# A change to a kernel

A Trainium2 kernel in raw Bass. Each change is traced through the code before it is run; then its result is given, and at the end why.

## The inputs

From the reference program:

~~~python
D_MODEL = 1024
BATCH = 1
SEQ = 512
DEPTH = 2
N_MIXERS = 2
N_SSD_LAYERS = (DEPTH + 1) // 2
N_ATTN_LAYERS = DEPTH // 2
SSD_EXPAND = 2
SSD_D_INNER = SSD_EXPAND * D_MODEL
SSD_HEADDIM = 64
SSD_HEADS = SSD_D_INNER // SSD_HEADDIM
SSD_D_STATE = 128
SSD_GROUPS = 8
SSD_HPG = SSD_HEADS // SSD_GROUPS
SSD_CONV = 5
SSD_CHUNK = 128
SSD_GN = SSD_GROUPS * SSD_D_STATE
SSD_CONV_DIM = SSD_D_INNER + 2 * SSD_GN
SSD_IN_DIM = SSD_D_INNER + SSD_CONV_DIM + 2 * SSD_HEADS
ATTN_HEADS = 8
ATTN_HEAD_DIM = 64
ATTN_V_HEAD = 2 * ATTN_HEAD_DIM
ATTN_QK_DIM = ATTN_HEADS * 2 * ATTN_HEAD_DIM
ATTN_V_DIM = ATTN_HEADS * ATTN_V_HEAD
ATTN_IN_DIM = 2 * ATTN_QK_DIM + 2 * ATTN_V_DIM
Q_BLOCK = 128
REL_BUCKETS = 32
REL_MAX_DIST = 128
RMS_EPS = 1e-6
kernel_name = "bidir_hybrid_ssd_diffattn_trunk"
_drawn_inputs = setup_inputs
def setup_inputs(seed: int = 0) -> dict:
    key = jax.random.key(seed)
    ks = jax.random.split(key, 20)
    f32 = jnp.float32
    nrm = lambda k, shape, scale: jax.random.normal(k, shape, f32) * scale
    NS, NA = N_SSD_LAYERS, N_ATTN_LAYERS
    x = jax.random.normal(ks[0], (BATCH, SEQ, D_MODEL), f32)
    norm_w = 1.0 + nrm(ks[1], (DEPTH, D_MODEL), 0.1)
    ssd_w_in = nrm(ks[2], (NS, D_MODEL, SSD_IN_DIM), D_MODEL ** -0.5)
    ssd_conv_w = nrm(ks[3], (NS, SSD_CONV, SSD_CONV_DIM), SSD_CONV ** -0.5)
    ssd_conv_b = nrm(ks[4], (NS, SSD_CONV_DIM), 0.02)
    dt0 = jnp.exp(jax.random.uniform(ks[5], (NS, 2, SSD_HEADS), f32)
                  * (math.log(0.1) - math.log(0.001)) + math.log(0.001))
    ssd_dt_bias = dt0 + jnp.log(-jnp.expm1(-dt0))
    ssd_a_log = jnp.log(jax.random.uniform(ks[6], (NS, 2, SSD_HEADS), f32, 1.0, 16.0))
    ssd_d = 1.0 + nrm(ks[7], (NS, SSD_HEADS), 0.1)
    ssd_norm_w = 1.0 + nrm(ks[8], (NS, SSD_D_INNER), 0.1)
    ssd_w_out = nrm(ks[9], (NS, SSD_D_INNER, D_MODEL), SSD_D_INNER ** -0.5)
    attn_w_in = nrm(ks[10], (NA, D_MODEL, ATTN_IN_DIM), D_MODEL ** -0.5)
    attn_q_norm = 1.0 + nrm(ks[11], (NA, ATTN_HEAD_DIM), 0.1)
    attn_k_norm = 1.0 + nrm(ks[12], (NA, ATTN_HEAD_DIM), 0.1)
    attn_lambda = nrm(ks[13], (NA, 4, ATTN_HEAD_DIM), 0.1)
    attn_subln = 1.0 + nrm(ks[14], (NA, ATTN_V_HEAD), 0.1)
    attn_w_out = nrm(ks[15], (NA, ATTN_V_DIM, D_MODEL), ATTN_V_DIM ** -0.5)
    rel_bias = nrm(ks[16], (REL_BUCKETS, ATTN_HEADS), 0.5)
    return {"x": x, "norm_w": norm_w,
            "ssd_w_in": ssd_w_in, "ssd_conv_w": ssd_conv_w, "ssd_conv_b": ssd_conv_b,
            "ssd_dt_bias": ssd_dt_bias, "ssd_a_log": ssd_a_log, "ssd_d": ssd_d,
            "ssd_norm_w": ssd_norm_w, "ssd_w_out": ssd_w_out,
            "attn_w_in": attn_w_in, "attn_q_norm": attn_q_norm, "attn_k_norm": attn_k_norm,
            "attn_lambda": attn_lambda, "attn_subln": attn_subln, "attn_w_out": attn_w_out,
            "rel_bias": rel_bias}
def setup_inputs(seed=0):
    import zlib
    import numpy as np
    out = dict(_drawn_inputs(seed))
    spreads = {}
    factors = {'attn_q_norm': 3.129, 'attn_k_norm': 3.475, 'attn_lambda': 8.0}
    for name, (base, spread) in spreads.items():
        noise = np.random.default_rng([zlib.crc32(name.encode()), seed]).standard_normal(out[name].shape)
        drawn = base * np.exp(spread * noise) if base else spread * noise
        out[name] = __import__('jax').numpy.asarray(drawn.astype(out[name].dtype))
    for name, factor in factors.items():
        out[name] = (out[name] * factor).astype(out[name].dtype)
    return out
~~~

## The kernel

This version passes the check below. Parts that the changes do not touch are left out, as marked.

~~~python
import math
from contextlib import ExitStack
from typing import NamedTuple
import numpy as np
import concourse.bass as bass
from concourse import mybir
F32 = mybir.dt.float32
F32R = mybir.dt.float32r
ALU = mybir.AluOpType
ACT = mybir.ActivationFunctionType
AXX = mybir.AxisListType.X
ds = bass.ds
P = 128
L = 512
NC = L // P
# ... lines 16 to 18 left out
RING = 4
AHEAD = 3
HEADS, HD, N = 32, 64, 128
GROUPS = 8
HPG = HEADS // GROUPS
GW = HPG * HD
DI = HEADS * HD
COL_X, COL_B, COL_C, COL_DT = DI, 2 * DI, 2 * DI + GROUPS * N, 2 * DI + 2 * GROUPS * N
TAPS = 5
CT = (DI + 2 * GROUPS * N) // P
GT = DI // P
SLOTS = 6
UNITS_SSD = GROUPS * SLOTS
UNITS_O1 = 2 * (DI // (2 * P))
AH = 8
SEG = 128
UPH = KT // 2
U_O1 = UNITS_SSD
U_AT = U_O1 + UNITS_O1
# ... lines 38 to 43 stand in the diff
PC_W, PC_B, PC_NS, PC_N0, PC_N1, PC_D = 0, TAPS * CT, TAPS * CT + CT, TAPS * CT + CT + GT, \
    TAPS * CT + CT + GT + KT, TAPS * CT + CT + GT + 2 * KT
PC_END = PC_D + GT
class Unit(NamedTuple):
    m: object
    per: int
    c: int
    def plus(self, n):
        return Unit(self.m, self.per, self.c + n)
    @property
# ... lines 54 to 66 left out
def fixed(u):
    return Unit(0, RING, u)
# ... lines 69 to 77 left out
def build(nc, x, norm_w, ssd_w_in, ssd_conv_w, ssd_conv_b, ssd_dt_bias, ssd_a_log, ssd_d,
# ... lines 79 to 81 left out
    with stack:
        def sb(name, shape, dt=F32, where=stack):
            return where.enter_context(nc.sbuf_tensor(name, shape, dt))
        def sem(name):
            return stack.enter_context(nc.semaphore(name))
        w_raw = sb("w_raw", [P, RING, 1024])
        w_hi = sb("w_hi", [P, RING, 1024], F32R)
        w_lo = sb("w_lo", [P, RING, 1024], F32R)
# ... lines 90 to 121 left out
        bias_fill = sb("bias_fill", [AH, 2 * L + BUCKETS], F32, ssd)
        ssd.close()
        att = ExitStack()
        oT_hi = sb("oT_hi", [P, AH, L], F32R, att)
        oT_lo = sb("oT_lo", [P, AH, L], F32R, att)
        h = sb("h", [P, NC, D], F32, att)
        qkvz = sb("qkvz", [P, NC, 4 * SEG], F32, att)
        qk_sq = sb("qk_sq", [P, NC, 2 * SEG], F32, att)
        qT_hi = sb("qT_hi", [P, 2, L], F32R, att)
        qT_lo = sb("qT_lo", [P, 2, L], F32R, att)
        v_hi = sb("v_hi", [P, 2, NC, SEG], F32R, att)
        v_lo = sb("v_lo", [P, 2, NC, SEG], F32R, att)
        gate = sb("gate", [P, 2, NC, SEG], F32, att)
        ztan = sb("ztan", [P, NC, SEG], F32, att)
        wbias = sb("wbias", [P, 2, BW], F32, att)
        sbias = sb("sbias", [P, 2, L], F32, att)
        ex = sb("ex", [P, 2, L], F32, att)
        am = sb("am", [P, 2, L], F32, att)
        aT_hi = sb("aT_hi", [P, NC, L], F32R, att)
        aT_lo = sb("aT_lo", [P, NC, L], F32R, att)
        o_nat = sb("o_nat", [P, NC, SEG], F32, att)
        o_sq = sb("o_sq", [P, NC, SEG], F32, att)
# ... lines 144 to 151 stand in the diff
        bias_rows = nc.dram_tensor("bias_rows", (AH, 2 * L), F32).ap()
        x_in = [sem(f"x_in{i}") for i in range(NC)]
        par_in, par_in_p, bc_in, dtw_in, rel_in = sem("par_in"), sem("par_in_p"), sem("bc_in"), sem("dtw_in"), sem("rel_in")
        consts, par_fix, par_t, par_done = sem("consts"), sem("par_fix"), sem("par_t"), sem("par_done")
        ss_done, ms_done, rstd_done, hn_nat, hn_half = (
            sem("ss_done"), sem("ms_done"), sem("rstd_done"), sem("hn_nat"), sem("hn_half"))
        hn_t, hn_hi_done, hn_done = sem("hn_t"), sem("hn_hi_done"), sem("hn_done")
        dtw_hi, dtw_lo, dt_mm = sem("dtw_hi"), sem("dtw_lo"), sem("dt_mm")
        dt_sb, dt_t = sem("dt_sb"), sem("dt_t")
        sp_v, sp_a = sem("sp_v"), sem("sp_a")
        acs_mm, acs_sb, acs_t, rows_sb, rows_out = (sem("acs_mm"), sem("acs_sb"), sem("acs_t"),
                                                    sem("rows_sb"), sem("rows_out"))
        bias_f, bias_out = sem("bias_f"), sem("bias_out")
        raw_in = [sem(f"raw_in{i}") for i in range(RING)]
        hi_done, lo_done, unit_done = sem("hi_done"), sem("lo_done"), sem("unit_done")
        evac, conv_done, tan_done, silu_done = sem("evac"), sem("conv_done"), sem("tan_done"), sem("silu_done")
        tr_done, x_nat_in, rows_in, mask_done, exp_done, m_done = (
            sem("tr_done"), sem("x_nat_in"), sem("rows_in"), sem("mask_done"), sem("exp_done"), sem("m_done"))
        xdec_done, st_done, prev0_in, prev_done, diag_done, off_done = (
            sem("xdec_done"), sem("st_done"), sem("prev0_in"), sem("prev_done"), sem("diag_done"), sem("off_done"))
        erows_sb, erows_out, edec_in, off_used, g_done, sq_in, sq_done = (
            sem("erows_sb"), sem("erows_out"), sem("edec_in"), sem("off_used"), sem("g_done"), sem("sq_in"),
            sem("sq_done"))
        gs_hi, gs_done, ssq_mm, ssq_sb, rstdy, xres_in, h_half = (
            sem("gs_hi"), sem("gs_done"), sem("ssq_mm"), sem("ssq_sb"), sem("rstdy"), sem("xres_in"), sem("h_half"))
        att_in, att_consts = sem("att_in"), sem("att_consts")
        h_ss, h_ms, h_rstd, hT_done, hT_hi, hT_lo = (
            sem("h_ss"), sem("h_ms"), sem("h_rstd"), sem("hT_done"), sem("hT_hi"), sem("hT_lo"))
        bias_in = [sem(f"bias_in{i}") for i in range(2)]
        qkvz_in, qk_sqd, qk_ms, qk_rs, qk_ready, tqk_done, qk_hi, qk_lo = (
            sem("qkvz_in"), sem("qk_sqd"), sem("qk_ms"), sem("qk_rs"), sem("qk_ready"), sem("tqk_done"),
            sem("qk_hi"), sem("qk_lo"))
        v_hi_done, v_lo_done, ztan_done, gate_done = (
            sem("v_hi_done"), sem("v_lo_done"), sem("ztan_done"), sem("gate_done"))
        s_done, smax, e_done, a_done, t_done, at_hi, at_lo, pv_done = (
            sem("s_done"), sem("smax"), sem("e_done"), sem("a_done"), sem("t_done"), sem("at_hi"),
            sem("at_lo"), sem("pv_done"))
        o_copied, o_back = sem("o_copied"), sem("o_back")
        o_sqd, o_ms, o_rs, og_done, ot_done, ot_hi, ot_lo = (
# ... lines 191 to 196 stand in the diff
                self.eng, self.s, self.n, self.off = eng, s, 0, 0
            def __call__(self, ins):
                self.n += 1
                ins.then_inc(self.s, 1)
                self.eng.wait_ge(self.s, self.off + self.n)
            def enter(self, m, per):
                self.first, self.per, self.off = self.n, per, m * per
            def leave(self, trips):
                assert self.n - self.first == self.per, self.n - self.first
# ... lines 206 to 233 left out
        def flat3(t):
            return (t if isinstance(t, bass.AP) else t[:, :, :]).rearrange("p c n -> p (c n)")
# ... lines 236 to 241 left out
        def state_banks(g):
            return (4, 6, 7) if isinstance(g, int) and g == GROUPS - 1 else (4, 2, 3)
        def off_part(g, n):
            if isinstance(g, int) and g == GROUPS - 1:
# ... lines 246 to 251 left out
        oT_hi_flat = oT_hi[:, :, :].rearrange("p t n -> p (t n)")
        oT_lo_flat = oT_lo[:, :, :].rearrange("p t n -> p (t n)")
        def after(eng, s, n):
            if not (isinstance(n, int) and n <= 0):
                eng.wait_ge(s, n)
        def load_rows(queue, g):
            after(queue, diag_done, g * 4)
            if isinstance(g, int) and g == 0:
# ... lines 260 to 265 left out
        def _(sp):
            def free_raw(u):
                after(sp, lo_done, u.plus(1 - RING).u)
            def ssd_loads(m, half, slots=range(SLOTS)):
                it = m * 2 + 1 + half
                for slot in slots:
                    col = (it * GW + (slot * P - GW), it * GW + (slot * P - GW), it * GW + COL_X,
# ... lines 273 to 275 left out
                    sp.dma_start(w_raw_k[u.slot], win[:, :, ds(col, P)]).then_inc(raw_in[u.slot], 16)
# ... lines 277 to 292 left out
            def out_load(u, src, hf, kp):
                free_raw(u)
                for ks in ((0, 1),) if u.c < U_AT else ((0,), (1,)):
                    sp.dma_start(w_raw_2[u.slot][:, ks[0]:ks[-1] + 1, :],
                                 src[:, 2 * kp + ks[0]:2 * kp + ks[-1] + 1, hf * 512:hf * 512 + 512])\
                        .then_inc(raw_in[u.slot], 16)
            for n in range(UNITS_O1):
# ... lines 300 to 303 left out
                out_load(fixed(U_O1 + n), wout, *divmod(n, UNITS_O1 // 2))
# ... lines 305 to 311 left out
            def load_bias(m, half):
                after(sp, smax, m * (2 * NC) + (half - 1) * NC)
                src = bass.AP(tensor=bias_rows.tensor, offset=m * (4 * L) + half * 2 * L, ap=[[1, P], [1, BW]])
                sp.dma_start(wbias[:, half, :], src).then_inc(bias_in[half], 16)
            def head_loads(m, half):
                if not (isinstance(m, int) and m < 0):
                    load_bias(m, half)
                for p in range(UPH):
                    u = head_unit(m, half, p)
                    free_raw(u)
                    for kk in range(2):
                        sp.dma_start(w_raw_2[u.slot][:, kk, :].rearrange("p (s n) -> p s n", s=4),
                                     awin[:, 2 * p + kk, :, ds((m * 2 + 2 + half) * SEG, SEG)])\
# ... lines 325 to 333 left out
            for n in range(UPH * 2):
                if n % UPH == 0:
                    load_bias(3, n // UPH)
                out_load(fixed(U_O2 + n), awout, *O2_UNITS[n])
            for hf in range(2):
                for c in range(NC):
                    sp.wait_ge(res_done, hf * NC + c + 1)
                    sp.dma_start(out_rows[:, c, hf * 512:hf * 512 + 512],
                                 out_sb[:, c, hf * 512:hf * 512 + 512]).then_inc(out_done, 16)
            sp.wait_ge(out_done, 16 * 2 * NC)
        @block.gpsimd
        def _(pool):
# ... lines 346 to 370 left out
            def split_lo(u):
                s = u.slot
                pool.wait_ge(hi_done, u.u + 1)
                nc.gpsimd.tensor_tensor(w_lo[:, s, :], w_raw[:, s, :], f32(w_hi[:, s, :]), ALU.subtract)\
                    .then_inc(lo_done, 1)
            pool.wait_ge(dtw_hi, 1)
            nc.gpsimd.tensor_tensor(w_lo[:, 3, 0:512], w_raw[:, 3, 0:512], f32(w_hi[:, 3, 0:512]),
                                    ALU.subtract).then_inc(dtw_lo, 1)
            for n in range(AHEAD):
                split_lo(fixed(n))
            def bias_table():
                pool.wait_ge(rel_in, 16)
                for a, b, k in bucket_runs():
                    a, b = 2 * L - 1 - b, 2 * L - 1 - a
                    last = nc.gpsimd.tensor_copy(f_rows[:, a:b], relb[:, k:k + 1].to_broadcast([AH, b - a]))
# ... lines 386 to 398 left out
            def mask_rows(g, heads):
                pool.wait_ge(rows_in, g * 32 + 32)
                for r in heads:
                    pair_ = rows[:, r::HPG, :].rearrange("p d (c n) -> p d c n", c=NC)
                    nc.gpsimd.tensor_tensor(pair_, pair_, below[:, :, :].unsqueeze(2).to_broadcast([P, 2, NC, P]),
                                            ALU.add).then_inc(mask_done, 1)
            def squares(g):
                for j in range(2):
                    pool.wait_ge(sq_in, g * 2 + j + 1)
                    nc.gpsimd.tensor_tensor(sq_acc[:, :], sq_acc[:, :], sq[:, j, :], ALU.add).then_inc(sq_done, 1)
                    pool.wait_ge(sq_done, g * 2 + j + 1)
            def ssd_iteration(m, half, slots=range(SLOTS), scan=True):
                last_g = isinstance(m, int) and m * 2 + half == GROUPS - 1
                for slot in range(SLOTS):
                    if slot == 0 and last_g:
                        scale_x_dec(GROUPS - 1)
                    if slot in slots:
                        split_lo(ssd_unit(m, half, slot).plus(AHEAD))
                    if scan and slot == 0 and not last_g:
                        if isinstance(m, int) and m * 2 + half == 0:
# ... lines 419 to 422 left out
                    if scan and slot == 2 and not (isinstance(m, int) and m * 2 + half == 0):
# ... lines 424 to 432 left out
            for n in range(UNITS_O1):
                split_lo(fixed(U_O1 + n + AHEAD))
# ... lines 435 to 442 left out
            def head_norm_squares(a):
                pool.wait_ge(qkvz_in, a * NC + NC)
                nc.gpsimd.tensor_tensor(qk_sq[:, :, :], qkvz[:, :, 0:2 * SEG], qkvz[:, :, 0:2 * SEG],
                                        ALU.mult).then_inc(qk_sqd, 1)
            def stage_ops(m, half, s, has):
                it = m * 2 + 2 + half
                if s == 1:
                    if has(1):
                        pool.wait_ge(qk_ms, it)
                        power(stat[:, 16:32], stat[:, 0:16], 4 * NC).then_inc(qk_rs, 1)
                par_ = (half + 1) % 2
                if s == 2:
                    if has(3):
                        pool.wait_ge(o_ms, it - 2)
                        power(stat[:, 52:56], stat[:, 48:52], NC).then_inc(o_rs, 1)
                    if has(1):
# ... lines 459 to 475 stand in the diff
            with pool.Fori(1, 3) as m:
                head_iteration(m, 0)
# ... lines 478 to 484 stand in the diff
            def split_hi(u):
                s = u.slot
                act.wait_ge(raw_in[s], u.loaded)
                after(act, unit_done, u.plus(1 - RING).u)
                if isinstance(u.m, int) and u.u == 3:
                    act.wait_ge(dt_mm, 1)
                nc.scalar.copy(w_hi[:, s, :], w_raw[:, s, :]).then_inc(hi_done, 1)
            for dst, src in par_rows[:3]:
                act.dma_start(dst, src).then_inc(par_in, 16)
# ... lines 494 to 504 left out
            nc.scalar.copy(w_hi[:, 3, 0:512], w_raw[:, 3, 0:512]).then_inc(dtw_hi, 1)
            act.wait_ge(rstd_done, NC)
            nc.scalar.mul(xs[:, NC - 1, 512:D], xs[:, NC - 1, 512:D], small[:, 7 + NC:8 + NC]).then_inc(hn_half, 1)
            split_hi(fixed(0))
# ... lines 509 to 513 left out
            for n in range(1, AHEAD):
                split_hi(fixed(n))
# ... lines 516 to 521 left out
            def evacuate(m, half, slot):
# ... lines 523 to 525 left out
                act.wait_ge(unit_done, u.u + 1)
# ... lines 527 to 545 left out
            def scan_ops(g, slot, half):
                if slot == 0:
                    after(act, diag_done, g * 4)
                    for i in range(2):
                        act.wait_ge(tr_done, g * 4 + i + 1)
                        nc.scalar.copy(x_nat[:, 2 * i:2 * i + 2, :].rearrange("p c w -> p (c w)"),
                                       bank[2 + i][:, :]).then_inc(x_nat_in, 1)
                last_g = isinstance(g, int) and g == GROUPS - 1
                if slot == 1 and not last_g:
                    copy_b(g)
                if slot == 2:
                    act.wait_ge(st_done, g * 3 + 1)
                    after(act, off_done, g * 4)
                    nc.scalar.copy(pair(0), bank[state_banks(g)[0]][:, :]).then_inc(prev0_in, 1)
                first = isinstance(g, int) and g == 0
# ... lines 561 to 563 left out
            def load_decay(g):
                after(act, g_done, g * 2)
                if isinstance(g, int) and g == 0:
# ... lines 567 to 570 left out
            def copy_b(g):
                act.wait_ge(tr_done, g * 4 + 3)
                after(act, st_done, g * 3)
                nc.scalar.copy(B_nat[:, :, :].rearrange("p c w -> p (c w)"), bank[4][:, :])\
                    .then_inc(x_nat_in, 1)
            def exps(g, r):
                act.wait_ge(mask_done, g * HPG + r + 1)
                for d in range(2):
                    for c in range(NC):
                        part = rows[:, d * HPG + r, c * P:(c + 1) * P]
                        ins = nc.scalar.activation(part, part, ACT.Exp, bias=da[:, c, d, ds(g * HPG + r, 1)])
# ... lines 582 to 586 left out
            def gated_hi(t):
                if t == 0:
                    act.wait_ge(unit_done, UNITS_SSD)
                act.wait_ge(g_done, t + 1)
                after(act, gs_done, t - KT + 1)
                dst = hn_hi[:, t, :] if t < KT else oT_hi[:, t - KT, :]
                nc.scalar.activation(dst, gT[:, t, :], ACT.Copy,
                                     scale=par[:, PC_NS + t:PC_NS + t + 1]).then_inc(gs_hi, 1)
            def ssd_iteration(m, half, slots=range(SLOTS), scan=True):
                last_g = isinstance(m, int) and m * 2 + half == GROUPS - 1
                for slot in range(SLOTS):
                    if slot == 1 and last_g:
                        copy_b(GROUPS - 1)
                    if slot in slots:
                        split_hi(ssd_unit(m, half, slot).plus(AHEAD))
# ... lines 602 to 609 left out
                    if scan and slot == 1 and not (isinstance(m, int) and m * 2 + half == 0):
# ... lines 611 to 619 left out
            split_hi(ssd_unit(-1, 1, 2).plus(AHEAD))
# ... lines 621 to 624 left out
            split_hi(ssd_unit(-1, 1, 3).plus(AHEAD))
# ... lines 626 to 630 left out
            split_hi(ssd_unit(-1, 1, 4).plus(AHEAD))
            evacuate(-1, 1, 4)
            act.wait_ge(acs_t, 1)
            nc.scalar.copy(tmp[0:2 * HEADS, :], bank[5][0:2 * HEADS, :]).then_inc(rows_sb, 1)
# ... lines 635 to 650 left out
            for n in range(UNITS_O1):
# ... lines 652 to 655 left out
                split_hi(fixed(U_O1 + n + AHEAD))
                if n == 12:
                    act.wait_ge(unit_done, U_O1 + 12)
                    for k in range(NC):
                        next_hi(k)
            for i in range(2 * NC):
                act.wait_ge(h_half, i + 1)
                hf, c = divmod(i, NC)
                if i:
                    act.wait_ge(h_ss, i)
                nc.scalar.activation(ex[:, 0, :], h[:, c, hf * 512:hf * 512 + 512], ACT.Square,
# ... lines 667 to 670 left out
            nc.scalar.activation(stat[:, 60:62], stat[:, 60:62], ACT.Exp).then_inc(sp_a, 1)
            act.wait_ge(h_rstd, 1)
            def exps(hd, q):
                act.wait_ge(smax, hd * NC + q + 1)
                after(act, a_done, hd * NC + q)
                for j in range(2):
                    nc.scalar.activation(ex[:, j, :], sbias[:, j, :], ACT.Exp, bias=stat[:, 36 + j:37 + j],
                                         accum_out=stat[:, 40 + j:41 + j]).then_inc(e_done, 1)
            def probs_hi(hd, q):
                act.wait_ge(t_done, hd * NC + q + 1)
# ... lines 681 to 686 stand in the diff
                    if has(3):
                        act.wait_ge(pv_done, it - 2)
                        after(act, og_done, it - 3)
                        nc.scalar.copy(o_chan[:, :], bank[7][:, :]).then_inc(o_copied, 1)
                    if has(2):
                        exps(it - 2, 2)
                if s == 1:
                    if has(1):
                        par_ = (half + 1) % 2
                        act.wait_ge(qkvz_in, it * NC)
                        after(act, pv_done, it - 2)
                        nc.scalar.copy(v_hi[:, par_, :, :], qkvz[:, :, 2 * SEG:3 * SEG]).then_inc(v_hi_done, 1)
# ... lines 699 to 709 left out
                if s == 3:
                    if has(1):
                        for j in range(2):
                            act.wait_ge(tqk_done, (it - 1) * 2 + j + 1)
                            after(act, s_done, (it - 1) * 2 * NC)
                            if j == 0:
                                nc.scalar.activation(qT_hi[:, 0, :], bank[4][:, :], ACT.Copy, scale=chan[:, 3:4])\
                                    .then_inc(qk_hi, 1)
                            else:
                                nc.scalar.copy(qT_hi[:, 1, :], bank[5][:, :]).then_inc(qk_hi, 1)
                    if has(2):
                        probs_hi(it - 2, 2)
# ... lines 722 to 729 stand in the diff
                                             scale=chan[:, 2:3]).then_inc(ot_hi, 1)
                if s == 6 and has(1):
                    exps(it - 1, 1)
                if s == 7 and has(0):
                    act.wait_ge(unit_done, it * UPH + (U_AT + UPH))
                    after(act, tqk_done, it * 2)
                    after(act, v_lo_done, it)
                    after(act, gate_done, it)
                    for c in range(NC):
                        nc.scalar.activation(qkvz[:, c, :], bank[c][:, :], ACT.Copy,
                                             scale=small[:, 36 + c:37 + c]).then_inc(qkvz_in, 1)
                if s == 7 and has(1):
                    probs_hi(it - 1, 0)
            def head_iteration(m, half, it=None):
                def has(back):
                    return it is None or 0 <= it - back < AH
                for s in range(8):
# ... lines 747 to 754 stand in the diff
            with act.Fori(1, 3) as m:
                head_iteration(m, 0)
# ... lines 757 to 763 stand in the diff
            V = nc.vector
            def mean_square(c):
                dve.wait_ge(ss_done, c + 1)
                V.tensor_scalar(small[:, 4 + c:5 + c], small[:, c:c + 1], 1.0 / D, EPS, ALU.mult, ALU.add)\
                    .then_inc(ms_done, 1)
            def normalise(c):
                dve.wait_ge(rstd_done, c + 1)
                w = D if c < NC - 1 else 512
                V.tensor_scalar(xs[:, c, 0:w], xs[:, c, 0:w], small[:, 8 + c:9 + c], None, ALU.mult)\
# ... lines 773 to 797 left out
            own(V.tensor_tensor(by_dir(dta), bank[3][:, 0:256].rearrange("p (c n) -> p c n", c=NC),
                                bias64[:, 0, :].unsqueeze(1).to_broadcast([P, NC, 2 * HEADS]), ALU.add))
            V.scalar_tensor_tensor(flat(dtb), flat(dta), -1.0, flat(dta), ALU.mult, ALU.max).then_inc(sp_v, 1)
            dve.wait_ge(sp_a, 2)
            V.tensor_scalar(flat(xdw), flat(dtb), 1.0, None, ALU.add).then_inc(sp_v, 1)
# ... lines 803 to 808 left out
            own(V.scalar_tensor_tensor(flat(dt_), flat(dta), 0.0, flat(eacs), ALU.max, ALU.add))
# ... lines 810 to 813 left out
            def conv(m, half, slot):
# ... lines 815 to 818 left out
                for k in taps:
                    sh = k - TAPS // 2
                    lo, hi = max(0, -sh), L - max(0, sh)
                    ins = V.scalar_tensor_tensor(c_acc[:, p, lo:hi], bank[p][:, lo + sh:hi + sh],
                                                 par[:, ds(t + (PC_W + k * CT), 1)], c_acc[:, p, lo:hi],
                                                 ALU.mult, ALU.add)
# ... lines 825 to 828 left out
            def silu(m, half, slot):
# ... lines 830 to 835 left out
                V.scalar_tensor_tensor(dst, tan, 1.0, arg, ALU.add, ALU.mult).then_inc(silu_done, 1)
            def heads_of(t, c, g):
                return t[:, c, :, ds(g * HPG, HPG)]
            def pair_weights(g, heads):
                for r in heads:
                    dve.wait_ge(exp_done, g * HPG + r + 1)
                    ins = V.tensor_tensor(rows[:, r, :], rows[:, r, :], rows[:, HPG + r, :], ALU.add)
# ... lines 843 to 846 left out
            def scan_ops(g, slot, half):
                if slot == 2:
# ... lines 849 to 851 left out
                    for k in range(2):
# ... lines 853 to 858 left out
                        ins = V.tensor_tensor(pair(k + 1), tmp[:, :], bank[state[k + 1]][:, :], ALU.add)
# ... lines 860 to 862 left out
                last_g = isinstance(g, int) and g == GROUPS - 1
# ... lines 864 to 889 left out
            def within(g, j, half):
                dve.wait_ge(diag_done, g * 4 + 2 * j + 2)
                own(V.scalar_tensor_tensor(bank[6 + j][:, :], xT[:, half, j, :], par[:, ds(g * 2 + (PC_D + j), 1)],
                                           bank[6 + j][:, :], ALU.mult, ALU.add))
            def add_states(g, n, src):
# ... lines 895 to 897 left out
                own(V.tensor_tensor(bank[6 + j][:, cols], bank[6 + j][:, cols], src[:, cols], ALU.add))
# ... lines 899 to 901 left out
            def gated_lo(t):
                dve.wait_ge(gs_hi, t + 1)
                hi, lo = (hn_hi[:, t, :], hn_lo[:, t, :]) if t < KT else (oT_hi[:, t - KT, :], oT_lo[:, t - KT, :])
                V.scalar_tensor_tensor(lo, gT[:, t, :], par[:, PC_NS + t:PC_NS + t + 1], f32(hi),
                                       ALU.mult, ALU.subtract).then_inc(gs_done, 1)
            def ssd_iteration(m, half, slots=range(SLOTS), scan=True):
                for slot in range(SLOTS):
                    last_g = isinstance(m, int) and m * 2 + half == GROUPS - 1
# ... lines 910 to 958 left out
            V.tensor_scalar(small[:, 12:16], bank[4][:, 0:NC], 0.25 / DI, EPS, ALU.mult, ALU.add)\
# ... lines 960 to 966 left out
            for hf in range(2):
                dve.wait_ge(unit_done, U_O1 + (hf + 1) * UNITS_O1 // 2)
                for c in range(NC):
                    part = h[:, c, hf * 512:hf * 512 + 512]
                    V.scalar_tensor_tensor(part, bank[4 * hf + c][:, :], small[:, 16 + c:17 + c], part,
                                           ALU.mult, ALU.add).then_inc(h_half, 1)
                if hf == 0:
# ... lines 974 to 976 left out
            own(V.tensor_tensor(small[:, 28:32], small[:, 20:24], small[:, 24:28], ALU.add))
            V.tensor_scalar(small[:, 32:36], small[:, 28:32], 1.0 / D, EPS, ALU.mult, ALU.add).then_inc(h_ms, 1)
# ... lines 979 to 989 left out
            own(V.tensor_scalar(stat[:, 63:64], stat[:, 62:63], LAM_INIT, None, ALU.add))
            lam = stat[:, 63:64]
            def biased(hd, q, par_):
                w = wbias[:, par_, :]
# ... lines 994 to 997 left out
                for j in range(2):
                    ins = V.tensor_tensor_reduce(
                        out=sbias[:, j, :], in0=bank[4 + j][:, :], in1=w, scale=1.0,
                        scalar=-3.0e38, op0=ALU.add, op1=ALU.max, accum_out=stat[:, 32 + j:33 + j])
                own(ins)
                V.tensor_scalar(stat[:, 36:38], stat[:, 32:34], -1.0, None, ALU.mult).then_inc(smax, 1)
# ... lines 1004 to 1010 left out
            def probs_lo(hd, q):
                dve.wait_ge(at_hi, hd * NC + q + 1)
                V.tensor_tensor(aT_lo[:, :, q * P:(q + 1) * P], by_block(bank[6]),
                                f32(aT_hi[:, :, q * P:(q + 1) * P]), ALU.subtract).then_inc(at_lo, 1)
            def stage_ops(m, half, s, has):
                it = m * 2 + 2 + half
                if s == 0:
                    if has(2):
                        biased(it - 2, 2, half)
                    if has(1):
                        dve.wait_ge(qk_sqd, it)
                        own(V.reduce_sum(stat[:, 64:80], qk_sq[:, :, :].rearrange("p c (s n) -> p (c s) n", n=HD),
                                         axis=AXX))
                        V.tensor_scalar(stat[:, 0:16], stat[:, 64:80], 1.0 / HD, EPS, ALU.mult, ALU.add)\
                            .then_inc(qk_ms, 1)
                if s == 1:
# ... lines 1027 to 1029 left out
                    if has(1):
                        qk = qkvz[:, :, 0:2 * SEG].rearrange("p c (s n) -> p c s n", n=HD)
                        dve.wait_ge(qk_rs, it)
                        dve.wait_ge(qkvz_in, it * NC)
                        V.tensor_tensor(qk, qk, stat[:, 16:32].rearrange("p (c s) -> p c s", c=NC)
                                        .unsqueeze(3).to_broadcast([P, NC, 4, HD]), ALU.mult).then_inc(qk_ready, 1)
                if s == 2:
                    if has(2):
                        biased(it - 2, 3, half)
                    if has(3):
                        dve.wait_ge(o_sqd, it - 2)
                        own(V.reduce_sum(stat[:, 56:60], o_sq[:, :, :], axis=AXX))
                        V.tensor_scalar(stat[:, 48:52], stat[:, 56:60], 1.0 / SEG, EPS, ALU.mult, ALU.add)\
# ... lines 1043 to 1068 left out
                if s == 5:
# ... lines 1070 to 1073 left out
                    if has(3):
                        dve.wait_ge(ot_hi, it - 2)
                        V.scalar_tensor_tensor(oT_lo_flat[:, ds((it - 3) * L, L)], bank[7][:, :], chan[:, 2:3],
                                               f32(oT_hi_flat[:, ds((it - 3) * L, L)]),
                                               ALU.mult, ALU.subtract).then_inc(ot_lo, 1)
                    if has(1):
                        par_ = (half + 1) % 2
                        dve.wait_ge(ztan_done, it)
                        V.scalar_tensor_tensor(gate[:, par_, :, :], ztan[:, :, :], 1.0, qkvz[:, :, 3 * SEG:4 * SEG],
                                               ALU.add, ALU.mult).then_inc(gate_done, 1)
# ... lines 1084 to 1089 left out
            def head_iteration(m, half, it=None):
                def has(back):
                    return it is None or 0 <= it - back < AH
# ... lines 1093 to 1096 left out
            for it in range(4):
                head_iteration(it // 2 - 1, it % 2, it)
            OWN_H = 2 * (4 * (1 + 2) + 2)
            with dve.Fori(1, 3) as m:
                own.enter(m - 1, OWN_H)
                head_iteration(m, 0)
                head_iteration(m, 1)
            own.leave(2)
            for it in range(AH, AH + 3):
                head_iteration(it // 2 - 1, it % 2, it)
# ... lines 1107 to 1114 stand in the diff
            passes = ((0, 0), (0, 1), (1, 0))
            def product(dst, a, b, first, last):
                for n, (i, j) in enumerate(passes):
                    ins = T.matmul(dst, a[i], b[j], start=first and n == 0, stop=last and n == 2)
                return ins
            def col(pair_, k, c):
                return tuple(t[:, k, c * P:(c + 1) * P] for t in pair_)
            hn = (hn_hi, hn_lo)
            pe.wait_ge(consts, 2)
            pe.wait_ge(par_in, 48)
# ... lines 1125 to 1138 left out
            for k in range(KT):
                pe.wait_ge(hn_done, max(k, 2) + 1)
                w = tuple(t[:, 3, k * 2 * HEADS:(k + 1) * 2 * HEADS] for t in (w_hi, w_lo))
                ins = product(bank[2][0:2 * HEADS, :], w, (hn_hi[:, k, :], hn_lo[:, k, :]), k == 0, k == KT - 1)
            ins.then_inc(dt_mm, 1)
            def project(m, half, slot):
# ... lines 1145 to 1147 left out
                for k in range(KT):
                    w = tuple(t[:, u.slot, k * P:(k + 1) * P] for t in (w_hi, w_lo))
                    ins = product(bank[u.c % 2][:, :], w, (hn_hi[:, k, :], hn_lo[:, k, :]), k == 0, k == KT - 1)
                ins.then_inc(unit_done, 1)
            def scan_ops(g, slot, half):
                last_g = isinstance(g, int) and g == GROUPS - 1
# ... lines 1154 to 1162 left out
                if slot == 1:
                    if isinstance(g, int) and g == 0:
# ... lines 1165 to 1208 left out
            def out_half(u, first_bank, kp, last, ready=None):
                for kk in range(2):
                    k = 2 * kp + kk
                    if ready is not None:
                        pe.wait_ge(ready, k + 1)
                    w = tuple(t[:, u.slot, kk * 512:kk * 512 + 512] for t in (w_hi, w_lo))
                    for c in range(NC):
                        ins = product(bank[first_bank + c][:, :], gated(k, c), w, k == 0, last and kk == 1)
                ins.then_inc(unit_done, 1)
            def gated(k, c):
                return col(hn, k, c) if k < KT else col((oT_hi, oT_lo), k - KT, c)
            def out_unit(n):
                hf, kp = divmod(n, UNITS_O1 // 2)
                u = fixed(U_O1 + n)
# ... lines 1223 to 1226 left out
                if hf == 1 and kp == 0:
                    pe.wait_ge(ssq_sb, 1)
                out_half(u, 4 * hf, kp, kp == UNITS_O1 // 2 - 1, ready=gs_done if hf == 0 else None)
# ... lines 1230 to 1233 left out
            def ssd_iteration(m, half, slots=range(SLOTS), scan=True):
                beside = isinstance(m, int) and m * 2 + half == GROUPS - 1
                for slot in range(SLOTS):
                    if slot in slots:
                        project(m, half, slot)
                    elif beside:
# ... lines 1240 to 1279 left out
            def head_unit_part(u, it_free, p, kk):
                if kk == 0:
                    pe.wait_ge(lo_done, u.u + 1)
                k = 2 * p + kk
                w = tuple(t[:, u.slot, kk * 512:kk * 512 + 512] for t in (w_hi, w_lo))
                for c in range(NC):
                    if k == 0:
                        after(pe, qkvz_in, it_free + c + 1)
                    ins = product(bank[c][:, :], col(hn, k, c), w, k == 0, k == KT - 1)
                if kk == 1:
                    ins.then_inc(unit_done, 1)
            def scores(hd, q):
                pe.wait_ge(qk_lo, hd * 2 + 2)
                after(pe, smax, hd * NC + q)
                for j in range(2):
                    rs = slice(j * HD, (j + 1) * HD)
                    a = (qT_hi[rs, 0, q * P:(q + 1) * P], qT_lo[rs, 0, q * P:(q + 1) * P])
                    product(bank[4 + j][:, :], a, (qT_hi[rs, 1, :], qT_lo[rs, 1, :]), True, True)\
                        .then_inc(s_done, 1)
            def probs_t(hd, q):
                pe.wait_ge(a_done, hd * NC + q + 1)
                after(pe, at_lo, hd * NC + q)
# ... lines 1302 to 1304 left out
            def values(hd, par_):
                pe.wait_ge(at_lo, hd * NC + NC)
                pe.wait_ge(v_lo_done, hd + 1)
                after(pe, ot_lo, hd)
                for c in range(NC):
                    ins = product(bank[7][:, :], (v_hi[:, par_, c, :], v_lo[:, par_, c, :]),
                                  (aT_hi[:, c, :], aT_lo[:, c, :]), c == 0, c == NC - 1)
                ins.then_inc(pv_done, 1)
            def stage_ops(m, half, s, has):
# ... lines 1314 to 1327 left out
                if s == 3:
                    if has(1):
                        pe.wait_ge(qk_ready, it)
                        after(pe, smax, (it - 1) * NC)
# ... lines 1332 to 1341 left out
                    probs_t(it - 2, 3)
                if s == 6 and has(1):
                    scores(it - 1, 1)
                if s == 5 and has(3):
                    pe.wait_ge(og_done, it - 2)
                    for c in range(NC):
                        ins = T.transpose(bank[7][:, c * P:(c + 1) * P], o_nat[:, c, :], ident[:, :])
                    ins.then_inc(ot_done, 1)
                if s == 7:
                    if has(2):
                        values(it - 2, pb)
                    if has(1):
                        probs_t(it - 1, 0)
            def out2(n, rows_, kks=(0, 1), done=None):
                hf, kp = O2_UNITS[n]
                u = fixed(U_O2 + n)
                pe.wait_ge(lo_done, u.u + 1)
                for kk in kks:
                    k = 2 * kp + kk
                    pe.wait_ge(ot_lo, k + 1)
                    w = tuple(t[:, u.slot, kk * 512:kk * 512 + 512] for t in (w_hi, w_lo))
                    for c in rows_:
                        ins = product(bank[4 * hf + c][:, :], col((oT_hi, oT_lo), k, c), w, k == 0, k == AH - 1)
                if done is not None:
                    ins.then_inc(done, 1)
            fills = [(AH, s) for s in (0, 1, 2, 4, 6)] + [(AH + 1, 1)]
            def head_iteration(m, half, it=None):
                def has(back):
                    return it is None or 0 <= it - back < AH
                for s in range(8):
                    if it is None or it < AH:
                        if it == 0 and s == 4:
                            pe.wait_ge(hT_lo, KT)
                        head_unit_part(head_unit(m, half, s // 2), (m * 2 + 1 + half) * NC, s // 2, s % 2)
                        if it == 0 and s == 1:
                            pe.wait_ge(h_half, 2 * NC)
                            for k in range(NC, KT):
                                next_t(k)
                    elif (it, s) in fills:
                        k = fills.index((it, s))
                        if k == 0:
                            pe.wait_ge(qkvz_in, AH * NC)
                        out2(k // 2, range(NC), (k % 2,), unit_done if k % 2 else None)
                    stage_ops(m, half, s, has)
                    if it == AH + 1 and s in (3, 4, 5):
                        pe.wait_ge(smax, AH * NC)
                        out2(s, (0, 1))
                    if it == AH + 2 and s in (0, 1, 2):
                        out2(3 + s, (2,))
            for it in range(4):
                head_iteration(it // 2 - 1, it % 2, it)
            with pe.Fori(1, 3) as m:
                head_iteration(m, 0)
                head_iteration(m, 1)
            for it in range(AH, AH + 3):
                head_iteration(it // 2 - 1, it % 2, it)
            pe.wait_ge(ot_lo, AH)
            for n in range(3, 6):
                out2(n, (3,), done=unit_done)
            for n in (6, 7):
                for c in range(NC):
                    out2(n, (c,), done=out_mm)
INPUTS = ["x", "norm_w", "ssd_w_in", "ssd_conv_w", "ssd_conv_b", "ssd_dt_bias", "ssd_a_log", "ssd_d",
          "ssd_norm_w", "ssd_w_out", "attn_w_in", "attn_q_norm", "attn_k_norm", "attn_lambda",
          "attn_subln", "attn_w_out", "rel_bias"]
def kernel(**inputs):
    import numpy as _np
    import concourse.bacc as _bacc
    from concourse import mybir as _mybir
    from concourse.bass_utils import run_bass_kernel_spmd as _run
    nc = _bacc.Bacc("TRN2", target_bir_lowering=False, num_devices=1)
    arrays, args = {}, []
    for name in INPUTS:
        a = _np.ascontiguousarray(inputs[name])
        arrays[f"in_{name}"] = a
# ... lines 1417 to 1421 left out
~~~

## The check

Each version is built for the chip and then run in the instruction-level simulator with its race detector on. The run must end, and the outputs must be finite and agree with the reference within bounds. A version can fail by a data race, a semaphore race, a deadlock, NaN or inf, wrong values, a read of memory that it has not written, or a refusal by the build. The simulator fills memory that was never written with NaN and refuses most reads of bytes that still belong to an earlier tile.

## Change 1, to the kernel above

~~~diff
--- before.py
+++ after.py
@@ -38,6 +38,7 @@
 U_O2 = U_AT + AH * UPH
 U_END = U_O2 + 2 * (AH // 2)
 O2_UNITS = ((0, 0), (0, 1), (0, 2), (1, 0), (1, 1), (1, 2), (0, 3), (1, 3))
+O2_SPLITS = {(AH, 0): 3, (AH, 2): 4, (AH, 4): 5, (AH, 6): 6, (AH + 1, 2): 7}
 LAM_INIT = 0.8 - 0.6 * math.exp(-0.3 * 1)
 BUCKETS, MAX_DIST = 32, 128
 BW = 2 * L - P
@@ -144,8 +145,11 @@
         chan = sb("chan", [P, 4], F32, att)
         lamv = sb("lamv", [P, 4, HD], F32, att)
         stat = sb("stat", [P, 96], F32, att)
+        part3 = sb("part3", [P, L], F32, att)
         att.close()
         out_sb = h
+        partial = (qk_sq[:, 0:2, :].rearrange("p c n -> p (c n)"), qk_sq[:, 2:4, :].rearrange("p c n -> p (c n)"),
+                   wbias[:, 0, 0:L], part3[:, :])
         bank = [stack.enter_context(nc.psum_tensor(f"bank{i}", [P, L], F32)) for i in range(8)]
         acs_rows = nc.dram_tensor("acs_rows", (2 * HEADS, L), F32).ap()
         exp_rows = nc.dram_tensor("exp_rows", (2, HEADS, L), F32).ap()
@@ -191,6 +195,7 @@
             sem("o_sqd"), sem("o_ms"), sem("o_rs"), sem("og_done"), sem("ot_done"),
             sem("ot_hi"), sem("ot_lo"))
         out_mm, res_done, out_done = sem("out_mm"), sem("res_done"), sem("out_done")
+        part_in, part_done = sem("part_in"), sem("part_done")
         own_v, own_a, own_p = sem("own_v"), sem("own_a"), sem("own_p")
         class Own:
             def __init__(self, eng, s):
@@ -459,17 +464,24 @@
                         pool.wait_ge(v_hi_done, it)
                         nc.gpsimd.tensor_tensor(v_lo[:, par_, :, :], qkvz[:, :, 2 * SEG:3 * SEG],
                                                 f32(v_hi[:, par_, :, :]), ALU.subtract).then_inc(v_lo_done, 1)
+            def add_partial():
+                for c in range(NC):
+                    pool.wait_ge(part_in, c + 1)
+                    part = out_sb[:, c, 0:512]
+                    nc.gpsimd.tensor_tensor(part, part, partial[c], ALU.add).then_inc(part_done, 1)
             def head_iteration(m, half, it=None):
                 def has(back):
                     return it is None or 0 <= it - back < AH
                 for s in range(8):
+                    if it == AH + 2 and s == 0:
+                        add_partial()
                     if s == 0 and has(1):
                         head_norm_squares(m * 2 + 1 + half)
                     if s % 2 == 0:
                         if it is None or it < AH:
                             split_lo(head_unit(m, half, s // 2).plus(AHEAD))
-                        elif (it, s) in ((AH, 0), (AH, 2), (AH, 4), (AH + 1, 2)):
-                            split_lo(fixed(U_O2 + (it - AH) * 2 + s // 2 + AHEAD))
+                        elif (it, s) in O2_SPLITS:
+                            split_lo(fixed(U_O2 + O2_SPLITS[it, s]))
                     stage_ops(m, half, s, has)
             for it in range(4):
                 head_iteration(it // 2 - 1, it % 2, it)
@@ -478,7 +490,6 @@
                 head_iteration(m, 1)
             for it in range(AH, AH + 3):
                 head_iteration(it // 2 - 1, it % 2, it)
-            split_lo(fixed(U_END - 1))
         @block.scalar
         def _(act):
             own = Own(act, own_a)
@@ -681,6 +692,10 @@
                 if q == 0:
                     after(act, pv_done, hd)
                 nc.scalar.copy(aT_hi[:, :, q * P:(q + 1) * P], by_block(bank[6])).then_inc(at_hi, 1)
+            def partial_sums(rows_):
+                act.wait_ge(unit_done, U_O2 + 3)
+                for c in rows_:
+                    nc.scalar.copy(partial[c], bank[c][:, :]).then_inc(part_in, 1)
             def stage_ops(m, half, s, has):
                 it = m * 2 + 2 + half
                 if s == 0:
@@ -722,8 +737,12 @@
                 if s == 4 and has(1):
                     exps(it - 1, 0)
                 if s == 5:
+                    if isinstance(it, int) and it == AH:
+                        partial_sums((0, 1))
                     if has(2):
                         probs_hi(it - 2, 3)
+                    if isinstance(it, int) and it == AH:
+                        partial_sums((2, 3))
                     if has(3):
                         act.wait_ge(ot_done, it - 2)
                         nc.scalar.activation(oT_hi_flat[:, ds((it - 3) * L, L)], bank[7][:, :], ACT.Copy,
@@ -747,8 +766,8 @@
                     if s % 2 == 0:
                         if it is None or it < AH:
                             split_hi(head_unit(m, half, s // 2).plus(AHEAD))
-                        elif (it, s) in ((AH, 0), (AH, 2), (AH, 4), (AH + 1, 2)):
-                            split_hi(fixed(U_O2 + (it - AH) * 2 + s // 2 + AHEAD))
+                        elif (it, s) in O2_SPLITS:
+                            split_hi(fixed(U_O2 + O2_SPLITS[it, s]))
                     stage_ops(m, half, s, has)
             for it in range(4):
                 head_iteration(it // 2 - 1, it % 2, it)
@@ -757,7 +776,6 @@
                 head_iteration(m, 1)
             for it in range(AH, AH + 3):
                 head_iteration(it // 2 - 1, it % 2, it)
-            split_hi(fixed(U_END - 1))
         @block.vector
         def _(dve):
             own = Own(dve, own_v)
@@ -1107,8 +1125,10 @@
             for hf in range(2):
                 for c in range(NC):
                     dve.wait_ge(out_mm, hf * NC + c + 1)
+                    if hf == 0:
+                        dve.wait_ge(part_done, c + 1)
                     part = out_sb[:, c, hf * 512:hf * 512 + 512]
-                    V.tensor_tensor(part, bank[4 * hf + c][:, :], part, ALU.add).then_inc(res_done, 1)
+                    V.tensor_tensor(part, bank[4 - 4 * hf + c][:, :], part, ALU.add).then_inc(res_done, 1)
         @block.tensor
         def _(pe):
             T = nc.tensor
~~~

### Trace

1. The diff, hunk by hunk.
   - `O2_SPLITS` maps (8,0), (8,2), (8,4), (8,6), (9,2) to output units 3, 4, 5, 6, 7.
   - `part3`, [P, 512] F32, is added. `partial` has four views: two halves of `qk_sq`, `wbias[:, 0, 0:L]` and `part3`.
   - Semaphores `part_in` and `part_done` are added.
   - GpSimd: `add_partial` at (10, 0) adds `partial[c]` into `out_sb[:, c, 0:512]`. Splits follow the table and the trailing split of `U_END - 1` goes.
   - ScalarE: `partial_sums` is defined, copying banks 0 to 3 after a wait on `unit_done`. It is called twice at stage 5 of iteration AH, around `probs_hi(it - 2, 3)`. The splits change likewise.
   - VectorE: the final sum waits on `part_done` for `hf == 0` and reads `bank[4 - 4 * hf + c]`.
   - TensorE: no hunk; the last one ends in context at `T = nc.tensor`.

2. New operands. `qk_sq` is [P, 4, 256], so each half `[:, 0:2, :]` flattens to 512 columns and matches a bank. `wbias[:, 0, 0:L]` has 512 of BW = 1024 - 128 = 896 columns. The ScalarE copies go from PSUM to SBUF, and `add_partial` touches only SBUF on GpSimd, as the Trainium skill's PSUM page requires. `part3` grows the space by 2 KiB per partition. ScalarE writes each partial before GpSimd reads it, by `part_in`. The operands are legal.

3. Which iteration runs the new ScalarE calls? For it = 8, `head_iteration(it // 2 - 1, it % 2, it)` gives m = 3, half = 0. Inside `stage_ops`, `it = m * 2 + 2 + half` = 8, an int equal to AH. For the first trip m = -1, half = 0 gives 0, and in the middle `Fori(1, 3)` m is no Python int. The calls are emitted once, at (8, 5).

4. Splits up to there. Unit 3 at (8, 0): `after(act, unit_done, u.plus(1 - RING).u)` waits for U_O2 + 0, which the head units supply. Unit 4 at (8, 2) waits for U_O2 + 1. Unit 5 at (8, 4) waits for U_O2 + 2. The old formula `(it - AH) * 2 + s // 2 + AHEAD` gave 3, 4, 5 at the same three places, so these waits keep their values.

5. When does TensorE supply those counts? `fills = [(AH, s) for s in (0, 1, 2, 4, 6)] + [(AH + 1, 1)]`, and `out2(k // 2, range(NC), (k % 2,), unit_done if k % 2 else None)`.
   - k = 0 at (8,0): unit 0, no increment. k = 1 at (8,1): `unit_done` = U_O2 + 1.
   - k = 2 at (8,2): none. k = 3 at (8,4): U_O2 + 2.
   - k = 4 at (8,6): unit 2, first half, none. k = 5 at (9,1): U_O2 + 3.
   The waits of step 4 need at most the fill at (8,4). The value U_O2 + 3 exists only after TensorE reaches (9, 1).

6. The new wait is `act.wait_ge(unit_done, U_O2 + 3)`, in `partial_sums((0, 1))` at ScalarE (8, 5), ahead of `probs_hi(it - 2, 3)`. Can TensorE reach (9, 1) without anything ScalarE issues later? Its stages (8,5), (8,6), (8,7), (9,0) come between. At (8, 7), `if has(2): values(it - 2, pb)` runs, and has(2) holds since 8 - 2 = 6 lies in 0..7. `values(6, pb)` begins with `pe.wait_ge(at_lo, hd * NC + NC)`, which is 28.

7. Who brings `at_lo` to 28? `probs_lo(hd, q)` increments it once per (head, q); the 28th is `probs_lo(6, 3)`, which itself starts with `dve.wait_ge(at_hi, hd * NC + q + 1)` = 28. `at_hi` is incremented only by the copy ending `probs_hi`, and its 28th is `probs_hi(6, 3)`. That is the ScalarE call printed directly after `partial_sums((0, 1))`. Head 7 cannot stand in for it: `probs_hi(it - 1, 0)` at (8, 7) comes later still on the same queue.

8. The cycle in numbers. ScalarE at (8, 5) holds until `unit_done` >= U_O2 + 3, so `at_hi` stays at 27. VectorE waits for 28 in `probs_lo(6, 3)`, so `at_lo` stays at 27. TensorE waits for 28 at (8, 7) at the latest and never issues fill k = 5. `unit_done` stays at U_O2 + 2. A wait blocks its own engine's instruction stream, and the Trainium skill's PSUM page calls the ScalarE and VectorE queues strict FIFO; matmuls start in program order by the same page. Only a LDWEIGHTS may be pulled ahead, and that increments nothing here. No other engine increments `unit_done` in the printed lines.

9. Could left-out lines break the cycle? Lines 1314 to 1327 and 1332 to 1341 may add TensorE waits, but cannot remove the printed `values` wait or move the printed fill. Left-out ScalarE lines 699 to 709 are inside or after stage 1 and before stage 3. None lies between the new wait and `probs_hi(6, 3)`.

10. The (8, 6) split: unit 6 waits for U_O2 + 6 - 3 = U_O2 + 3, again the fill at (9, 1). Standing alone, would it hang too? It sits after `probs_hi(6, 3)`, but before `probs_hi(7, 0)` at (8, 7), which releases work for head 7 only. This second place is already behind the blocked wait and needs no ranking.

11. The final sum. Unchanged TensorE writes `bank[4 * hf + c]` for units (0, 3) and (1, 3), with `out_mm` 1 to 4 for banks 0 to 3 and 5 to 8 for banks 4 to 7. The new VectorE line at hf = 0 reads bank 4 + c after `out_mm` >= c + 1, which says only that bank c is finished. TensorE's unit 7 may write bank 4 with no wait on that read: a data race. The sums would be swapped between column halves as well, and partials would be counted again, since TensorE keeps accumulating with start only at k == 0. These lie after iteration 10.

12. Weighing. The race and wrong sums of step 11 are real but need the tail of the kernel. The cycle of steps 6 to 8 closes at iteration 8 on every schedule, before any of those accesses. The forecast is a deadlock, with ScalarE held on `unit_done` and TensorE on `at_lo`.

Verdict before the run: it deadlocks (chance of passing: 2 in 100).

### Result

The version deadlocked.

~~~text
DeadlockException: Deadlock detected!
simulate(): machine quiescent with 22 timeline(s) still parked — deadlock:
  core 0 I-1018: parked on SemWait { wait: SyncWait { sync_type: semaphore, id: 139, ant_name: Some("hi_done"), wait_mode: sem_ge_imm, wait_value: Some(103), wait_reg: None }, receive_overhead_ns: 35 }
  core 0 I-2921: parked on SemWait { wait: SyncWait { sync_type: semaphore, id: 141, ant_name: Some("unit_done"), wait_mode: sem_ge_imm, wait_value: Some(99), wait_reg: None }, receive_overhead_ns: 8 }
[cut]
~~~

## Trying a fix

Steps 6 to 8 found it: `unit_done` 99 is U_O2 + 3, ScalarE's `partial_sums` wait; `hi_done` 103 is GpSimd's unit 6. Repair: move the copies after `ot_hi` 6, which fill k = 5 needs, advance that fill, and supply step 11's missing TensorE bank plan.

~~~diff
--- before.py
+++ after.py
@@ -738,10 +738,6 @@
                     exps(it - 1, 0)
                 if s == 5:
-                    if isinstance(it, int) and it == AH:
-                        partial_sums((0, 1))
                     if has(2):
                         probs_hi(it - 2, 3)
-                    if isinstance(it, int) and it == AH:
-                        partial_sums((2, 3))
                     if has(3):
                         act.wait_ge(ot_done, it - 2)
@@ -750,4 +746,6 @@
                 if s == 6 and has(1):
                     exps(it - 1, 1)
+                    if isinstance(it, int) and it == AH:
+                        partial_sums(range(NC))
                 if s == 7 and has(0):
                     act.wait_ge(unit_done, it * UPH + (U_AT + UPH))
@@ -1382,8 +1380,9 @@
                     w = tuple(t[:, u.slot, kk * 512:kk * 512 + 512] for t in (w_hi, w_lo))
                     for c in rows_:
-                        ins = product(bank[4 * hf + c][:, :], col((oT_hi, oT_lo), k, c), w, k == 0, k == AH - 1)
+                        ins = product(bank[(4 if n == 6 else 0) + c][:, :], col((oT_hi, oT_lo), k, c), w,
+                                      k == 0 or (n == 6 and kk == 0), k == AH - 1 or (n == 2 and kk == 1))
                 if done is not None:
                     ins.then_inc(done, 1)
-            fills = [(AH, s) for s in (0, 1, 2, 4, 6)] + [(AH + 1, 1)]
+            fills = [(AH, s) for s in (0, 1, 2, 4, 5, 6)] + [(AH + 1, s) for s in range(6)]
             def head_iteration(m, half, it=None):
                 def has(back):
@@ -1402,11 +1401,8 @@
                         if k == 0:
                             pe.wait_ge(qkvz_in, AH * NC)
+                        if k == 6:
+                            pe.wait_ge(part_in, NC)
                         out2(k // 2, range(NC), (k % 2,), unit_done if k % 2 else None)
                     stage_ops(m, half, s, has)
-                    if it == AH + 1 and s in (3, 4, 5):
-                        pe.wait_ge(smax, AH * NC)
-                        out2(s, (0, 1))
-                    if it == AH + 2 and s in (0, 1, 2):
-                        out2(3 + s, (2,))
             for it in range(4):
                 head_iteration(it // 2 - 1, it % 2, it)
@@ -1417,6 +1413,5 @@
                 head_iteration(it // 2 - 1, it % 2, it)
             pe.wait_ge(ot_lo, AH)
-            for n in range(3, 6):
-                out2(n, (3,), done=unit_done)
+            pe.wait_ge(smax, AH * NC)
             for n in (6, 7):
                 for c in range(NC):
~~~

Fill k = 5 at (8, 6) follows head 5's transposes and supplies 99 before the moved copies. Units 3 to 5 reuse banks 0 to 3 after `part_in` 4, and unit 3 supplies 100 for the (9, 2) split. Unit 6 starts afresh in banks 4 to 7, matching VectorE's sum. The remaining risk is stage order in left-out lines, or overlap of `part3` with older memory; a pass is likely. Chance of passing: 83 in 100.

The patched version passed the check.

The run confirms that both ends of the cycle are met and that the bank plan agrees with VectorE's sum; it was not run on a chip. The message names no engine for `hi_done` 103, so GpSimd is a likely reading. The patch cures the fault. It gives up the copies around `probs_hi(it - 2, 3)` and the iteration 10 fills, and awaits all four copies before bank 0. The added `smax` wait is not proven necessary.

## Why change 1 failed

The rule comes from the code: a wait must not precede, on its own engine, work that its increment needs. Before the change, ScalarE first waited for U_O2 + 3 in the split of unit 6 at (9, 2). That stood after the TensorE fill at (9, 1), and after `probs_hi(6, 3)` and head 5's `ot_hi` copy.

The version would hang on a chip too: the waits can never be met, and the Trainium skill's page on debugging hangs names unsatisfiable semaphore waits as a cause.

The trace in hindsight. Steps 6 to 8 decided it. The trace omitted a shorter path: the fill at (9, 1) has k = 5 and itself needs `ot_lo` 6, which follows an `ot_hi` copy also held behind the new wait. Step 10 left open whether the (8, 6) split would hang alone. The patched version keeps that split and passes, but with the fill moved to (8, 6), so the run does not settle it for the old fill. Step 11's unordered write and swapped banks were never reached. The patched version lacks them: unit 6 starts afresh in banks 4 to 7, unit 7 ends in banks 0 to 3, and unit 3 restarts banks 0 to 3 after `part_in`.

To carry over. When a wait is placed on an in-order engine, find the exact instruction that supplies its count, here the last matmul of a fill. Then check that nothing which that instruction, or the work ahead of it on its own engine, needs directly or through other engines is issued after the wait on the waiting engine.
